# A change to a kernel

A Trainium2 kernel in raw Bass. Each change is traced through the code before it is run; then its result is given, and at the end why.

## The inputs

From the reference program:

~~~python
D_MODEL = 1024
BATCH = 1
SEQ = 1024
DEPTH = 1
HEAD_DIM = 64
RWKV_HEADS = 8
RWKV_WIDTH = RWKV_HEADS * HEAD_DIM
DECAY_LORA = 32
AAA_LORA = 32
ATTN_HEADS = 8
ATTN_WIDTH = ATTN_HEADS * HEAD_DIM
MIX_WIDTH = RWKV_WIDTH + ATTN_WIDTH
Q_RANK = 256
KV_RANK = 128
IDX_HEADS = 4
IDX_DIM = 64
TOPK_MAX = 256
Q_BLOCK = 128
NORM_EPS = 1e-6
LN_EPS = 1e-5
GN_EPS = 64e-5
SHIFT_SIZES = [RWKV_WIDTH, RWKV_WIDTH, RWKV_WIDTH, DECAY_LORA, AAA_LORA]
SHIFT_COLS = sum(SHIFT_SIZES)
IN_SIZES = [SHIFT_COLS, RWKV_WIDTH, Q_RANK, KV_RANK, IDX_DIM, IDX_HEADS, ATTN_WIDTH]
IN_COLS = sum(IN_SIZES)
SHIFT_SPLITS = np.cumsum(SHIFT_SIZES)[:-1].tolist()
IN_SPLITS = np.cumsum(IN_SIZES)[:-1].tolist()
DEPTH_2 = 2
MLA_HEADS = 4
QK_NOPE = 128
QK_ROPE = 64
V_HEAD = 128
Q_RANK_2 = 384
KV_RANK_2 = 256
ROPE_THETA = 10000.0
HG_HEADS = 4
HG_KEY = 128
HG_VAL = 128
HG_CHUNK = 64
MLA_WIDTH = MLA_HEADS * V_HEAD
HG_WIDTH = HG_HEADS * HG_VAL
HG_FDIM = HG_HEADS * HG_KEY
DENSE_FF = 2816
def setup_inputs(seed=0):
    out = dict(first_inputs(seed))
    for name, value in second_inputs(seed + 1).items():
        if name != "x":
            out[name + "_2"] = value
    return out
def setup_inputs(seed=0):
    import zlib
    import numpy as np
    out = dict(_drawn_inputs(seed))
    spreads = {}
    factors = {'k_k': 3.022,
     'kv_norm_g': 3.813,
     'kidx_g': 3.337,
     'kidx_b': 4.185,
     'q_a_norm_2': 4.445,
     'kv_a_norm_2': 3.872,
     'hg_lower_bounds_2': 6.107,
     'hg_out_norm_2': 4.143,
     'ffn_norm_2': 2.842}
    for name, (base, spread) in spreads.items():
        noise = np.random.default_rng([zlib.crc32(name.encode()), seed]).standard_normal(out[name].shape)
        drawn = base * np.exp(spread * noise) if base else spread * noise
        out[name] = __import__('jax').numpy.asarray(drawn.astype(out[name].dtype))
    for name, factor in factors.items():
        out[name] = (out[name] * factor).astype(out[name].dtype)
    return out
~~~

## The kernel

This version passes the check below. Parts that the changes do not touch are left out, as marked.

~~~python
import math
from contextlib import ExitStack
import numpy as np
import concourse.bass as bass
from concourse import mybir
F32 = mybir.dt.float32
F32R = mybir.dt.float32r
I32 = mybir.dt.int32
U32 = mybir.dt.uint32
ALU = mybir.AluOpType
ACT = mybir.ActivationFunctionType
AX = mybir.AxisListType.X
T = 1024
D = 1024
P = 128
NT = T // P
KD = D // P
HALF = 512
NEG = -1.0e30
TAKEN = -3.0e38
CH = 64
NCH = T // CH
LEVELS = 6
TOPK = 256
IDX_HEADS = 4
SLOTS = 256
NEXP = 8
NPASS = 2 * T // SLOTS + NEXP - 1
# ... lines 29 to 48 left out
    def __init__(self, eng, sem, base=0):
        self.eng, self.sem, self.base, self.n = eng, sem, base, 0
# ... lines 51 to 54 left out
class Core:
    def __init__(self, nc, dram, ctx):
        self.nc, self.dram, self.ctx = nc, dram, ctx
        self.ps = ctx.enter_context(nc.psum_tensor("ps", [P, 8, HALF], F32))
# ... lines 59 to 61 left out
    def settle(self, eng):
        eng.sem_inc(self.passed, 1)
    def c(self, name, p0=0, p1=P):
        o, w = CST[name]
        return self.cst[p0:p1, o:o + w]
    def v(self, name, j, p0=0, p1=P):
        o, _ = VEC[name]
# ... lines 69 to 79 left out
    def sb(self, name, shape, dt=F32):
        return self.stack.enter_context(self.nc.sbuf_tensor(f"{self.name}_{name}", shape, dt))
# ... lines 82 to 90 left out
def pairs(eng, count, body, first=0):
# ... lines 92 to 104 left out
    st = Stage(core, "const")
# ... lines 106 to 108 left out
        def _(sp):
            sp.dma_start(core.cst[:, :], d["constants"]).then_inc(loaded, 16)
            sp.dma_start(core.vec[:, :], d["vectors"]).then_inc(loaded, 16)
            sp.wait_ge(loaded, 32)
    st.end()
def norm_transpose(core, name, x, xT, gain, source=None):
    nc = core.nc
    st = Stage(core, name)
# ... lines 117 to 124 left out
    summed, mean, root, inverse = st.sem("summed"), st.sem("mean"), st.sem("root"), st.sem("inverse")
    scaled, turned, placed = st.sem("scaled"), st.sem("turned"), st.sem("placed")
# ... lines 127 to 130 left out
            def _(sp):
                for b in range(NT):
                    sp.dma_start(x[:, b, :], source[b * P:(b + 1) * P, :]).then_inc(loaded[b], 16)
# ... lines 134 to 183 left out
        def _(pe):
            for b in range(NT):
                pe.wait_ge(scaled, b + 1)
                if b >= 2:
                    pe.wait_ge(placed, b - 1)
                for k in range(KD):
                    last = nc.tensor.transpose(ps4[:, b % 2, k, :], xs[:, b % 2, k * P:(k + 1) * P], core.c("eye"))
                last.then_inc(turned, 1)
    st.end()
def gemm_t(core, name, weights, count, kb, xT, dest, first=0, func=ACT.Copy):
    nc = core.nc
    st = Stage(core, name)
# ... lines 196 to 198 left out
    with nc.Block(name) as block:
        @block.sync
        def _(sp):
# ... lines 202 to 207 left out
            def ahead(n, u, i):
                sp.wait_ge(product, n - 1)
                load(n, u)
            pairs(sp, count, ahead, first=2)
        @block.tensor
        def _(pe):
            def one(n, u, i):
                pe.wait_ge(loaded[u], (i + 1) * 16)
                pe.wait_ge(psum_free, n + 1)
                for k in range(kb):
                    for h in range(2):
                        last = nc.tensor.matmul(core.ps[:, 2 * u + h, :], w[:, u, k * P:(k + 1) * P],
                                                xT[:, k, h * HALF:(h + 1) * HALF], start=(k == 0), stop=(k == kb - 1))
                last.then_inc(product, 1)
            pairs(pe, count, one)
        @block.scalar
        def _(act):
            act.sem_inc(psum_free, 2)
            def one(n, u, i):
                act.wait_ge(product, n + 1)
                nc.scalar.activation(dest(n), core.ps[:, 2 * u:2 * u + 2, :].rearrange("p a n -> p (a n)"),
                                     func).then_inc(psum_free, 1)
            pairs(act, count, one)
    st.end()
def projections(core, name, weights, xT, segments):
    nc = core.nc
    st = Stage(core, name)
    raw = st.sb("raw", [P, 2, KD * P])
# ... lines 236 to 255 left out
    with nc.Block(name) as block:
        @block.sync
        def _(sp):
# ... lines 259 to 263 left out
            def ahead(n, u, i):
                sp.wait_ge(split, n - 1)
                load(n, u)
            pairs(sp, total, ahead, first=2)
        @block.tensor
        def _(pe):
            def one(n, u, seg, m, i, spilled):
# ... lines 271 to 282 left out
        def _(act):
# ... lines 284 to 290 left out
            def one(n, u, seg, m, i, spilled):
# ... lines 292 to 309 left out
        def _(dve):
            def split_block(n, u):
                dve.wait_ge(rounded, n + 1)
                nc.vector.tensor_tensor(low[:, u, :], raw[:, u, :], high[:, u, :].bitcast(F32), ALU.subtract).then_inc(split, 1)
            pairs(dve, total, lambda n, u, i: split_block(n, u))
    st.end()
def shift_tokens(core, big, small, mix):
    nc = core.nc
    st = Stage(core, "shift")
    diff = st.sb("diff", [P, 2, T])
    subtracted, first_token, step = st.sem("subtracted"), st.sem("first_token"), st.sem("step")
# ... lines 321 to 324 left out
        def _(act):
            for n, p in enumerate(blocks):
                if n >= 2:
                    act.wait_ge(step, n - 1)
                nc.scalar.activation(diff[:, n % 2, 0:1], p[:, 0:1], ACT.Copy, scale=-1.0).then_inc(first_token, 1)
        @block.gpsimd
        def _(pool):
            for n, p in enumerate(blocks):
                if n >= 2:
                    pool.wait_ge(step, n - 1)
                nc.gpsimd.tensor_tensor(diff[:, n % 2, 1:T], p[:, 0:T - 1], p[:, 1:T], ALU.subtract).then_inc(subtracted, 1)
        @block.vector
        def _(dve):
            for n, p in enumerate(blocks):
                dve.wait_ge(subtracted, n + 1)
                dve.wait_ge(first_token, n + 1)
                nc.vector.scalar_tensor_tensor(p, diff[:, n % 2, :], core.v("mu", n), p, ALU.mult, ALU.add).then_inc(step, 1)
    st.end()
def rwkv_operands(core, big, small, decay_end, bonus, rate, cum):
    nc, d = core.nc, core.dram
    st = Stage(core, "operands")
# ... lines 346 to 353 left out
    a_link, d_link, scanned, squared, rooted, products, e1, e2, e3, u1, u2, u3 = (
        st.sem(x) for x in ("a_link", "d_link", "scanned", "squared", "rooted", "products",
                            "exp_up", "exp_before", "exp_down", "used_up", "used_before", "bonus_read"))
    with nc.Block("operands") as block:
        @block.sync
        def _(sp):
            sp.dma_start(up[:, 0, :], d["w_up"]).then_inc(loaded, 16)
            sp.dma_start(up[:, 1, :], d["a_up"]).then_inc(loaded, 16)
            sp.wait_ge(loaded, 32)
# ... lines 363 to 448 left out
def rwkv_chunks(core, big, decay_end, spare):
    nc = core.nc
    st = Stage(core, "chunks")
    H = 8
    x64 = st.sb("x64", [64, 4, H, CH])
    x128 = st.sb("x128", [P, 3, 4, CH])
# ... lines 455 to 464 left out
    state = st.sb("state", [64, H, CH])
# ... lines 466 to 469 left out
    ps = core.ps
    bank = lambda b: ps[0:64, b, :].rearrange("p (h n) -> p h n", h=H)
    NL = LEVELS - 1
    with nc.Block("chunks") as block:
        @block.gpsimd
        def _(pool):
            nc.gpsimd.memset(state[:, :, :], 0.0).then_inc(s["state_new"], 1)
            with pool.Fori(0, NCH, 1) as c:
                pool.wait_ge(s["state_new"], c + 1)
                nc.gpsimd.tensor_copy(x128[:, :, :, :], big[:, 2:5, :, bass.ds(c * CH, CH)]).then_inc(s["copied_p"], 1)
# ... lines 480 to 499 left out
        def _(dve):
            with dve.Fori(0, NCH, 1) as c:
# ... lines 502 to 509 left out
                lv = core.c("level", 0, 64).rearrange("p (l n) -> p l n", l=LEVELS)
# ... lines 511 to 519 left out
                eye = core.c("eye", 0, 64)[:, 0:64].unsqueeze(1).to_broadcast([64, H, CH])
# ... lines 521 to 538 left out
        def _(pe):
            mm = nc.tensor.matmul
# ... lines 541 to 554 left out
                        last = nc.tensor.transpose(ps[0:64, 4 + j, r * P:(r + 1) * P], x128[:, j, r, :], core.c("eye"))
# ... lines 556 to 600 left out
    st = Stage(core, "rwkv_out")
# ... lines 602 to 605 left out
    sums, centred, squared, meanvar, rooted, d_link = (
        st.sem(x) for x in ("sums", "centred", "squared", "meanvar", "rooted", "d_link"))
    with nc.Block("rwkv_out") as block:
        @block.tensor
        def _(pe):
            for m, x in enumerate((Y, var)):
                if m:
                    pe.wait_ge(squared, 1)
                for j in range(4):
                    for h in range(2):
                        last = nc.tensor.matmul(core.ps[:, 2 * j + h, :], core.c("heads"),
                                                x[:, j, h * HALF:(h + 1) * HALF], start=True, stop=True)
                last.then_inc(sums, 1)
        @block.scalar
        def _(act):
            act.wait_ge(centred, 1)
            nc.scalar.activation(wide(var), wide(dev), ACT.Square).then_inc(squared, 1)
            act.wait_ge(meanvar, 1)
            nc.scalar.activation(wide(var), wide(var), ACT.Sqrt).then_inc(rooted, 1)
# ... lines 625 to 642 left out
    st = Stage(core, name)
# ... lines 644 to 646 left out
    mean_ready, centred_done, squared, sums, meansq, rooted, d_link = (
        st.sem(x) for x in ("mean_ready", "centred", "squared", "sums", "meansq", "rooted", "d_link"))
    two = lambda b: core.ps[:, b:b + 2, :].rearrange("p a n -> p (a n)")
# ... lines 650 to 668 left out
        def _(act):
            for i, g in enumerate(groups):
                if g[4]:
                    act.wait_ge(centred_done, 1)
                for b in g[0]:
                    nc.scalar.activation(sq[:, b, :], x[:, b, :], ACT.Square).then_inc(squared, 1)
            for i, g in enumerate(groups):
                act.wait_ge(meansq, i + 1)
                nc.scalar.activation(inv[:, i, :], inv[:, i, :], ACT.Sqrt).then_inc(rooted, 1)
# ... lines 678 to 697 left out
def transposed_blocks(core, name, pairs_of):
    nc = core.nc
    st = Stage(core, name)
    turned, free = st.sem("turned"), st.sem("free")
# ... lines 702 to 704 left out
        def _(pe):
            for n, g in enumerate(groups):
                if n >= 2:
                    pe.wait_ge(free, n - 1)
                for m, (_, src) in enumerate(g):
                    last = nc.tensor.transpose(core.ps[:, n % 2, m * P:(m + 1) * P], src, core.c("eye"))
                last.then_inc(turned, 1)
        @block.scalar
        def _(act):
            for n, g in enumerate(groups):
                act.wait_ge(turned, n + 1)
                for m, (dst, _) in enumerate(g):
                    last = nc.scalar.activation(dst, core.ps[:, n % 2, m * P:m * P + dst.shape[1]], ACT.Copy)
                last.then_inc(free, 1)
# ... lines 719 to 723 left out
    st = Stage(core, "index")
# ... lines 725 to 730 left out
    two = lambda b, w: core.ps[:, b:b + 2, :].rearrange("p a n -> p (a n)")[:, 0:w]
# ... lines 732 to 746 left out
        def _(act):
            for n, (b, h) in enumerate(units):
                w = (b + 1) * P
                act.wait_ge(logits, n + 1)
                if n >= 2:
                    act.wait_ge(added, n - 1)
                nc.scalar.activation(relu[:, n % 2, 0:w], two(2 * (n % 4), w), ACT.Relu).then_inc(rectified, 1)
# ... lines 754 to 781 left out
def attention(core, name, heads, copies, scores, values, masks, scale, outT):
    nc = core.nc
    st = Stage(core, name)
    masked_s = st.sb("masked", [P, 2, T])
# ... lines 786 to 794 left out
    with nc.Block(name) as block:
        @block.gpsimd
        def _(pool):
            with pool.Fori(0, heads // 2, 1) as i:
                pool.wait_ge(s["drained"], i + 1)
                for u in range(2):
                    for dst, src in copies(2 * i + u, u):
                        nc.gpsimd.tensor_copy(dst, src).then_inc(s["fetched"], 1)
# ... lines 803 to 868 left out
        def _(act):
            with act.Fori(0, heads // 2, 1) as i:
                for k in range(U + 2):
                    if k < U:
# ... lines 873 to 876 left out
                        if k >= 2:
                            act.wait_ge(s["turned"], o - 1)
                        nc.scalar.activation(probs[:, k % 2, 0:w], masked_s[:, k % 2, 0:w], ACT.Exp, bias=stat[:, k % 2, 1:2],
                                             scale=scale, accum_out=stat[:, k % 2, 2:3]).then_inc(s["exps"], 1)
                    if 1 <= k <= U:
# ... lines 882 to 884 left out
                        act.wait_ge(s["turned"], o + 1)
                        if k >= 3:
                            act.wait_ge(s["pv"], o - 1)
                        nc.scalar.activation(probsT[:, (k - 1) % 2, 0:w], wide(4, w), ACT.Copy).then_inc(s["placed"], 1)
                    if k >= 2:
# ... lines 890 to 892 left out
                        nc.scalar.activation(at(outT, 2 * i + u)[:, b * P:(b + 1) * P], core.ps[:, 6 + k % 2, 0:P],
                                             ACT.Copy).then_inc(s["stored"], 1)
    st.end()
def pair_products(core, name, dst, units, gate=None, scale=1.0, rows=P):
    nc = core.nc
    st = Stage(core, name)
    product, free = st.sem("product"), st.sem("free")
    with nc.Block(name) as block:
# ... lines 901 to 912 left out
        if gate is None:
            @block.scalar
            def _(act):
                for n in range(len(units)):
                    act.wait_ge(product, n + 1)
                    nc.scalar.activation(dst(n), ps(n), ACT.Copy, scale=scale).then_inc(free, 1)
        else:
            @block.vector
            def _(dve):
                for n in range(len(units)):
                    dve.wait_ge(product, n + 1)
                    nc.vector.tensor_tensor(dst(n), ps(n), gate(n), ALU.mult).then_inc(free, 1)
# ... lines 925 to 927 left out
    st = Stage(core, name)
# ... lines 929 to 931 left out
        def _(sp):
            for dst, src in moves:
                sp.dma_start(dst, src).then_inc(loaded, 16)
            sp.wait_ge(loaded, 16 * len(moves))
    st.end()
def product_rows(core, name, lhsT, kb, weights, n_half, dst, source=None, out=None):
    nc = core.nc
    st = Stage(core, name)
    whole = not isinstance(lhsT, tuple)
    N = n_half * kb
    raw = st.sb("raw", [P, 2, HALF])
# ... lines 943 to 949 left out
    with nc.Block(name) as block:
        @block.sync
        def _(sp):
            for n in range(N):
# ... lines 954 to 956 left out
                sp.dma_start(raw[:, n % 2, :], weights[k * P:(k + 1) * P, h * HALF:(h + 1) * HALF]).then_inc(loaded[n % 2], 16)
# ... lines 958 to 966 left out
        def _(pe):
            for n in range(N):
                h, k = divmod(n, kb)
                pe.wait_ge(split, n + 1)
                for b in range(NT):
# ... lines 972 to 978 left out
                    if k == kb - 1:
                        last.then_inc(product, 1)
                        if b == NT - 1:
                            pe.wait_ge(product, (h + 1) * NT)
                            pe.sem_inc(used, 1)
# ... lines 984 to 986 left out
        def _(act):
            for n in range(N):
# ... lines 989 to 994 left out
                nc.scalar.activation(high[:, n % 2, :], raw[:, n % 2, :], ACT.Copy).then_inc(rounded, 1)
# ... lines 996 to 1018 left out
def norm_rows(core, name, x, gain_row, out=None, source=None):
    nc = core.nc
    st = Stage(core, name)
# ... lines 1022 to 1025 left out
    loaded, summed, mean, root, inverse, normed, written = (
        st.sem(n) for n in ("loaded", "summed", "mean", "root", "inverse", "normed", "written"))
    with nc.Block(name) as block:
        @block.sync
        def _(sp):
# ... lines 1031 to 1033 left out
            sp.dma_start(gain[:, :], gain_row.to_broadcast([P, D])).then_inc(loaded, 16)
# ... lines 1035 to 1040 left out
        def _(act):
            for b in range(NT):
                if source is not None:
                    act.wait_ge(x_loaded[b], 16)
                if b:
                    act.wait_ge(summed, b)
                nc.scalar.activation(junk[:, :], x[:, b, :], ACT.Square,
                                     accum_out=stat[:, 0, b:b + 1]).then_inc(summed, 1)
# ... lines 1049 to 1051 left out
        def _(dve):
            dve.wait_ge(summed, NT)
# ... lines 1054 to 1062 left out
def rope_tables(core, table):
    nc = core.nc
    st = Stage(core, "rope")
# ... lines 1066 to 1072 left out
    with nc.Block("rope") as block:
        @block.sync
        def _(sp):
            sp.dma_start(pos_i[:, :], core.dram["positions"].to_broadcast([P, T])).then_inc(loaded, 16)
# ... lines 1077 to 1094 left out
        def _(act):
            act.wait_ge(reduced, 1)
            nc.scalar.activation(table[:, :], ang[:, :], ACT.Sin).then_inc(sines, 1)
    st.end()
def rotate(core, name, blocks, table, dst):
    nc = core.nc
    st = Stage(core, name)
    scaled, product, free = st.sem("scaled"), st.sem("product"), st.sem("free")
    with nc.Block(name) as block:
        @block.vector
        def _(dve):
            for n, x in enumerate(blocks):
                nc.vector.tensor_tensor(x, x, table[:, :], ALU.mult).then_inc(scaled, 1)
# ... lines 1108 to 1118 left out
        def _(act):
            for n, x in enumerate(blocks):
                act.wait_ge(product, n + 1)
                nc.scalar.activation(dst[0:64, n, :], core.ps[0:64, 2 * (n % 4):2 * (n % 4) + 2, :].rearrange("p a n -> p (a n)"),
                                     ACT.Copy).then_inc(free, 1)
    st.end()
def gates_of_layer(core, name, l, qk, z):
    nc = core.nc
    st = Stage(core, name)
# ... lines 1128 to 1132 left out
    with nc.Block(name) as block:
        @block.scalar
        def _(act):
            act.wait_ge(shifted, 2)
            nc.scalar.activation(low[:, 2:4, :], low[:, 0:2, :], ACT.Exp).then_inc(exps, 1)
            nc.scalar.activation(wide(qk[:, 1]), wide(z), ACT.Sigmoid, scale=-1.0).then_inc(sig, 1)
# ... lines 1139 to 1144 left out
        def _(dve):
# ... lines 1146 to 1157 left out
                link(tt(low[:, 6, :], low[:, 6, :], low[:, 2, :], ALU.subtract))
            else:
                link(tt(low[:, 6, :], low[:, 2, :], low[:, 2, :], ALU.subtract))
            link(ts(low[:, 7, :], low[:, 6, :], -1.0, 1.0, ALU.mult, ALU.add))
            dve.wait_ge(sig, 2)
            for j in range(4):
                ts(qk[:, 1, j, :], qk[:, 1, j, :], low[:, 7, j:j + 1], None, ALU.mult)
                last = ts(z[:, j, :], z[:, j, :], low[:, 7, j:j + 1], low[:, 6, j:j + 1], ALU.mult, ALU.add)
            link(last)
            link(ts(wide(z), wide(z), 1e-30, None, ALU.max))
            ts(wide(small[:, :, :]), wide(z), tiny, 1 / tiny, ALU.min, ALU.mult).then_inc(ready, 1)
            dve.wait_ge(ready, 1)
            ts(wide(z), wide(z), tiny, None, ALU.max).then_inc(ready, 1)
            dve.wait_ge(logs, 2)
            tt(wide(z), wide(z), wide(small[:, :, :]), ALU.add)
    st.end()
def gated_chunks(core, name, qk, log_decays, inputs, oT):
# ... lines 1175 to 1280 stand in the diff
    st = Stage(core, name)
    sq = st.sb("sq", [P, 4, T])
    wide = lambda x: x.rearrange("p a n -> p (a n)")
    all8 = core.ps[:, :, :].rearrange("p b n -> p (b n)")
    squared, sums, meansq, rooted, d_link = (st.sem(x) for x in ("squared", "sums", "meansq", "rooted", "d_link"))
    with nc.Block(name) as block:
        @block.scalar
        def _(act):
            nc.scalar.activation(wide(sq[:, :, :]), wide(oT), ACT.Square).then_inc(squared, 1)
            act.wait_ge(meansq, 1)
            nc.scalar.activation(wide(sq[:, :, :]), wide(sq[:, :, :]), ACT.Sqrt).then_inc(rooted, 1)
        @block.tensor
        def _(pe):
            pe.wait_ge(squared, 1)
            for j in range(4):
                for h in range(2):
                    last = nc.tensor.matmul(core.ps[:, 2 * j + h, :], core.c("ones"), sq[:, j, h * HALF:(h + 1) * HALF],
                                            start=True, stop=True)
            last.then_inc(sums, 1)
        @block.vector
        def _(dve):
            link = Links(dve, d_link)
            dve.wait_ge(sums, 1)
            nc.vector.tensor_scalar(wide(sq[:, :, :]), all8, 1.0 / P, 1e-6, ALU.mult, ALU.add).then_inc(meansq, 1)
            link(nc.vector.tensor_tensor(wide(dst), wide(dst), wide(oT), ALU.mult))
            dve.wait_ge(rooted, 1)
            link(nc.vector.reciprocal(wide(sq[:, :, :]), wide(sq[:, :, :])))
            nc.vector.scalar_tensor_tensor(wide(dst), wide(dst), gain, wide(sq[:, :, :]), ALU.mult, ALU.mult)
    st.end()
def route(core, xT, gates, slots, experts, tiles):
    nc, d = core.nc, core.dram
    st = Stage(core, "route")
# ... lines 1313 to 1318 left out
    both = st.sb("both", [P, NT, NEXP])
# ... lines 1320 to 1325 left out
    first = st.sb("first", [P, NPASS + 1])
# ... lines 1327 to 1330 left out
        st.sem(x) for x in ("loaded", "product", "d_link", "exp", "counted", "ready", "cleared", "scattered", "ranked", "diffed"))
    with nc.Block("route") as block:
        @block.sync
        def _(sp):
            sp.dma_start(rw[:, :, :], d["router"]).then_inc(loaded, 16)
# ... lines 1336 to 1347 left out
                nc.tensor.matmul(core.ps[:, 1, b * 8:b * 8 + 8], core.c("earlier"), both[:, b, :], start=(b == 0), stop=True)
# ... lines 1349 to 1352 left out
        def _(act):
            act.wait_ge(diffed, 1)
            nc.scalar.activation(g[:, 1, :], g[:, 0, :], ACT.Exp).then_inc(e_done, 1)
# ... lines 1356 to 1408 left out
        def _(pool):
            nc.gpsimd.memset(zero[:, :], 0).then_inc(cleared, 1)
            pool.wait_ge(cleared, 1)
            nc.gpsimd.dma_start(d["slot_token"].rearrange("(p n) one -> p (n one)", p=P), zero[:, :]).then_inc(scattered, 16)
# ... lines 1413 to 1421 left out
def swiglu_passes(core, name, NC, weights, out, experts=None, tiles=None, residual=None):
    nc, d = core.nc, core.dram
    st = Stage(core, name)
    NB, AHEAD = 4, 2
# ... lines 1426 to 1428 left out
    raw = st.sb("raw", [P, NB, 3, D])
# ... lines 1430 to 1441 left out
    (y_loaded, indexed, gathered, turned, x_high, x_low, rounded, split, product, silu_done, hid_made, hid_rounded, hid_split, down,
     y_copied_a, y_copied_v, written) = (
        st.sem(x) for x in ("y_loaded", "indexed", "gathered", "turned", "x_high", "x_low", "rounded", "split", "product", "silu", "hid_made",
                            "hid_rounded", "hid_split", "down", "y_scalar", "y_vector", "written"))
    ps = core.ps
    SPLIT0 = 3 * NB
    bank = lambda u, m, width: ps[:, u % 2, m * SLOTS:m * SLOTS + width]
# ... lines 1449 to 1458 left out
    def passes(eng, body, otherwise=None):
# ... lines 1460 to 1473 left out
    with nc.Block(name) as block:
        @block.sync
        def _(sp):
            def fetch(e, f, v):
                row = f if e is None else e * NC + f
                src = weights[row] if isinstance(row, int) else weights[bass.ds(row, 1)].rearrange("a p n -> p (a n)")
                sp.dma_start(raw[:, v, :, :].rearrange("p a n -> p (a n)"), src).then_inc(loaded[v], 16)
            def one_pass(j, shift, e, e_next):
                def one(f, u):
                    sp.wait_ge(split, 3 * (j * NC + f - 1) + SPLIT0)
                    over = isinstance(f, int) and f + AHEAD >= NC
                    fetch(e_next if over else e, f + AHEAD - NC if over else f + AHEAD, (u + AHEAD) % NB)
# ... lines 1486 to 1492 left out
            else:
                first = sp.value_load(experts[0:1, 0:1], min_val=0, max_val=NEXP - 1)
# ... lines 1495 to 1503 left out
        def _(pool):
            def gather(j):
# ... lines 1506 to 1511 left out
                for a in range(2):
                    nc.gpsimd.indirect_dma_start(xs[:, a, :], None, d["h_rows"],
                                                 bass.IndirectOffsetOnAxis(ap=index[:, a:a + 1], axis=0)).then_inc(gathered, 16)
                pool.wait_ge(gathered, 32 * (j + 1))
            def fetch_rows(j):
                rows = slice((j % n_pass) * SLOTS, (j % n_pass + 1) * SLOTS)
                pool.dma_start(xs[:, :, :], d["h_rows"][rows, :].rearrange("(a p) n -> p a n", p=P)).then_inc(gathered, 32)
            if not routed:
                fetch_rows(0)
                for j in range(n_pass):
                    pool.wait_ge(turned, 2 * (j + 1))
# ... lines 1523 to 1527 left out
            with pool.Fori(0, n_pass, 1) as j:
                n = pool.value_load(tiles[0:1, bass.ds(j, 1)], min_val=0, max_val=2)
                with pool.If(n > 0):
                    pool.wait_ge(turned, 2 * (j + 1))
                    gather(j + 1)
        @block.tensor
        def _(pe):
            pe.sem_inc(down, 2)
            def turn(a):
                for k in range(KD):
                    last = nc.tensor.transpose(rows_psum[:, k, :], xs[:, a, k * P:(k + 1) * P], core.c("eye"))
                last.then_inc(turned, 1)
# ... lines 1540 to 1543 left out
            def one_pass(j, width, shift):
# ... lines 1545 to 1556 left out
                def one(f, u):
# ... lines 1558 to 1585 left out
        def _(act):
            act.sem_inc(y_copied_a, 2)
# ... lines 1588 to 1600 left out
            def one_pass(j, width, shift):
                def one(f, u):
# ... lines 1603 to 1608 left out
                    nc.scalar.activation(hid_high[:, u % 2, 0:width], hid[:, u % 2, 0:width], ACT.Copy).then_inc(hid_rounded, 1)
# ... lines 1610 to 1625 left out
        def _(dve):
# ... lines 1627 to 1629 left out
            else:
                dve.sem_inc(y_copied_v, 2)
            dve.sem_inc(hid_made, 2)
            dve.sem_inc(written, 16)
            dve.sem_inc(split, SPLIT0)
# ... lines 1635 to 1638 left out
            def split_chunk(v, n):
                for t in range(3):
                    dve.wait_ge(rounded, 3 * n + t + 1)
                    nc.vector.tensor_tensor(low[:, v, t, :], raw[:, v, t, :], high[:, v, t, :].bitcast(F32), ALU.subtract).then_inc(split, 1)
# ... lines 1643 to 1646 left out
            def one_pass(j, width, shift):
                def one(f, u):
# ... lines 1649 to 1669 left out
                elif width > P:
                    for h in range(2):
                        nc.vector.tensor_copy(y[:, 1, h * HALF:(h + 1) * HALF], ps[:, 6 + h, :]).then_inc(y_copied_v, 1)
                else:
                    nc.vector.tensor_copy(y[:, 0, HALF:D], ps[:, 5, :]).then_inc(y_copied_v, 2)
            passes(dve, one_pass)
    st.end()
def combine(core, x, source, gates, slots):
    nc, d = core.nc, core.dram
    st = Stage(core, "combine")
    rows = st.sb("rows", [P, 4, D])
# ... lines 1681 to 1683 left out
    with nc.Block("combine") as block:
        @block.sync
        def _(sp):
            for b in range(NT):
                sp.dma_start(x[:, b, :], source[b * P:(b + 1) * P, :]).then_inc(loaded[b], 16)
        @block.gpsimd
        def _(pool):
            for n in range(2 * NT):
                b, k = divmod(n, 2)
                if n >= 4:
                    pool.wait_ge(added, n - 3)
                nc.gpsimd.indirect_dma_start(rows[:, n % 4, :], None, d["y_slot"],
                                             bass.IndirectOffsetOnAxis(ap=slots[:, k, b:b + 1], axis=0)).then_inc(gathered[n % 4], 16)
# ... lines 1697 to 1710 left out
        core = Core(nc, dram, ctx)
# ... lines 1712 to 1728 left out
def expert_ffn(core, source, out):
    nc, d = core.nc, core.dram
    with nc.sbuf_tensor("gates", [P, 2, NT], F32) as gates, nc.sbuf_tensor("slots", [P, 2, NT], U32) as slots, \
            nc.sbuf_tensor("experts_of", [P, NPASS + 1], U32) as experts, nc.sbuf_tensor("tiles", [P, NPASS + 1], U32) as tiles:
# ... lines 1733 to 1742 left out
def mix_layer(core, l, table, source, out, dump):
    nc, d = core.nc, core.dram
    with ExitStack() as s1:
        sb = lambda name, shape: s1.enter_context(nc.sbuf_tensor(f"{name}{l}", shape, F32))
        mixT = sb("mixT", [P, 8, T])
        with ExitStack() as s2:
            sb2 = lambda name, shape: s2.enter_context(nc.sbuf_tensor(f"{name}{l}", shape, F32))
            z = sb2("z", [P, 4, T])
            qk = sb2("qk", [P, 2, 4, T])
            inputs = as_rows(mixT[:, 0:4, :])
# ... lines 1753 to 1760 left out
            log_decays = sb2("log_decays", [P, NT, HALF])
# ... lines 1762 to 1765 left out
        with ExitStack() as s2:
            sb2 = lambda name, shape: s2.enter_context(nc.sbuf_tensor(f"{name}{l}", shape, F32))
            turned = sb2("turned", [64, 5, T])
# ... lines 1769 to 1797 left out
def first_block(core, dump):
    nc, d = core.nc, core.dram
    with nc.sbuf_tensor("index_weight", [P, NT, IDX_HEADS], F32) as weight:
# ... lines 1801 to 1818 left out
        with nc.sbuf_tensor("mixT", [P, 8, T], F32) as mixT:
# ... lines 1820 to 1827 left out
def index_attention(core, weight, mixT):
    nc, d = core.nc, core.dram
    with ExitStack() as s:
        sb = lambda name, shape: s.enter_context(nc.sbuf_tensor(name, shape, F32))
# ... lines 1832 to 1849 left out
        half = lambda x, h: x[64 * (h % 2):64 * (h % 2) + 64, h // 2, :]
# ... lines 1851 to 1862 left out
def index_weights(core, small, weight):
    nc = core.nc
    st = Stage(core, "index_w")
    turned = st.sem("turned")
    with nc.Block("index_w") as block:
        @block.tensor
        def _(pe):
            for b in range(NT):
                last = nc.tensor.transpose(core.ps[:, b // 4, (b % 4) * P:(b % 4 + 1) * P], small[:, b * P:(b + 1) * P], core.c("eye"))
            last.then_inc(turned, 1)
        @block.scalar
        def _(act):
            act.wait_ge(turned, 1)
            for b in range(NT):
                o = (b % 4) * P + 64
                nc.scalar.activation(weight[:, b, :], core.ps[:, b // 4, o:o + IDX_HEADS], ACT.Copy, scale=IDX_HEADS ** -0.5)
    st.end()
def blocks_of(w, cols=P):
    k, n = w.shape
    return np.ascontiguousarray(w.reshape(k // P, P, n // cols, cols).transpose(2, 1, 0, 3).reshape(n // cols, P, (k // P) * cols))
# ... lines 1883 to 1885 left out
def padded(w):
    return np.concatenate([w, np.zeros((w.shape[0], -w.shape[1] % P), w.dtype)], 1)
def constants():
    c = np.zeros((P, NCST), np.float32)
    p = np.arange(P)[:, None]
    q = np.arange(64)[:, None]
    def put(name, value):
        o, w = CST[name]
        value = np.asarray(value, np.float32)
        c[:value.shape[0], o:o + w] = value
    put("eye", np.eye(P))
    put("ones", np.ones((P, P)))
    put("heads", (p // 64) == (np.arange(P)[None] // 64))
    n = np.arange(64)[None]
    put("upto", q <= n)
    put("before", q < n)
    lev = [((q >> (l + 1)) == (n >> (l + 1))) & (((q >> l) & 1) == 1) & (((n >> l) & 1) == 0) for l in range(LEVELS)]
# ... lines 1903 to 1909 stand in the diff
    put("below8", np.arange(8)[:, None] < np.arange(8)[None])
    put("fold", (p % 64) == n)
    u, t = np.arange(64)[:, None], np.arange(64)[None]
    groups = []
    for l in range(LEVELS):
        mid = (t >> (l + 1) << (l + 1)) + (1 << l) - 1
        groups.append(((u > mid) & (u <= t)) | ((u > t) & (u <= mid)))
    put("spans", np.concatenate(groups + [u <= t, u > t], 1))
    put("pass", np.broadcast_to(np.arange(NPASS + 1), (P, NPASS + 1)))
    return c
def laid_out(a):
    out = {"x": a["x"][0], "constants": constants()}
    w = a["w_in"][0]
    s, g = 1600, 2112
    w_in = np.concatenate([w[:, 0:1536], w[:, 1600:2112], w[:, 2112:2368], w[:, 2368:2496], w[:, 2496:2560], w[:, 2496:2560],
                           w[:, 2564:3076], padded(np.concatenate([w[:, 1536:1600], w[:, 2560:2564]], 1))], 1)
    out["w_in"] = blocks_of(w_in)
    z = np.zeros((32, 512), np.float32)
    out["w_up"] = np.concatenate([a["w_up"][0], z], 0)
    out["a_up"] = np.concatenate([z, a["a_up"][0]], 0)
    vec = np.zeros((P, NVEC), np.float32)
    def put(name, value):
        o, wd = VEC[name]
        value = np.asarray(value).reshape(-1)
        value = np.concatenate([value, np.zeros(wd * P - value.size, value.dtype)])
        vec[:, o:o + wd] = value.reshape(wd, P).T
    for name in ("norm_g", "w0", "a0", "k_k", "k_a", "r_k", "gn_g", "gn_b", "q_norm_g", "kv_norm_g"):
        put(name, a[name][0])
    put("mu", a["mu_shift"][0])
    put("kidx_g", np.concatenate([a["kidx_g"][0]] * 2))
    put("kidx_b", np.concatenate([a["kidx_b"][0]] * 2))
    for l in range(2):
        put(f"mix{l}", a["mix_norm_2"][l])
        put(f"ffn{l}", a["ffn_norm_2"][l])
        put(f"qa{l}", a["q_a_norm_2"][l])
        put(f"kva{l}", a["kv_a_norm_2"][l])
        put(f"hgn{l}", a["hg_out_norm_2"][l])
        put(f"lb{l}", a["hg_lower_bounds_2"][l])
    inv = (10000.0 ** (-np.arange(0, 64, 2) / 64.0)).astype(np.float32)
    put("inv", np.concatenate([inv] * 4))
    out["vectors"] = vec
    out["positions"] = a["positions_2"]
    for l in range(2):
        w = a["w_in_2"][l]
        pe = w[:, 640:704]
        swap = lambda x: np.concatenate([x[:, 32:], x[:, :32]], 1)
        out[f"w_in{l}"] = blocks_of(np.concatenate([w[:, 0:640], pe, swap(pe), w[:, 704:1728], w[:, 2240:2752]], 1))
# ... lines 1957 to 1997 left out
~~~

## The check

Each version is built for the chip and then run in the instruction-level simulator with its race detector on. The run must end, and the outputs must be finite and agree with the reference within bounds. A version can fail by a data race, a semaphore race, a deadlock, NaN or inf, wrong values, a read of memory that it has not written, or a refusal by the build. The simulator fills memory that was never written with NaN and refuses most reads of bytes that still belong to an earlier tile.

## Change 1, to the kernel above

~~~diff
--- before.py
+++ after.py
@@ -1175,106 +1175,156 @@
     nc = core.nc
     st = Stage(core, name)
     H = 4
-    lv = st.sb("lv", [64, 2, HALF])
-    span = st.sb("span", [P, H, 8, CH])
-    qs = st.sb("qs", [P, H, 8, CH])
-    ks = st.sb("ks", [P, H, 8, CH])
-    prod = st.sb("prod", [64, H, 7, CH])
-    attn = st.sb("attn", [64, H, CH])
-    kt = st.sb("kt", [64, H, P])
+    decays = st.sb("decays", [64, 2, HALF])
+    value = st.sb("value", [P, 2, HALF])
+    span = st.sb("span", [P, 2, H, 8, CH])
+    qs = st.sb("qs", [P, 2, H, 8, CH])
+    ks = st.sb("ks", [P, 2, H, 8, CH])
+    prod = st.sb("prod", [P, 2, 7, CH])
+    attn = st.sb("attn", [P, 2, CH])
+    kt = st.sb("kt", [P, 2, P])
     state = st.sb("state", [P, H, P])
-    names = ("fetched", "state_new", "summed", "span_exp", "q_ready", "k_ready", "raw", "k_end", "products", "masked", "attn_ready",
-             "turned", "k_rows", "o_ready", "o_stored")
+    names = ("decays_in", "value_in", "state_new", "summed", "span_exp", "q_ready", "k_ready", "raw", "k_end", "products", "masked",
+             "attn_ready", "turned", "k_rows", "o_ready", "o_stored")
     s = {x: st.sem(x) for x in names}
     ps = core.ps
-    last_cum = span[:, :, 6, CH - 1:CH]
+    half = lambda h: slice(64 * (h // 2), 64 * (h // 2) + 64)
+    o_psum = ps[:, 6, 256:512].rearrange("p (h n) -> p h n", h=H)
+    def skewed(eng, ahead, behind):
+        def step(n, u, i):
+            ahead(n, u, i)
+            behind(n - 1, 1 - u, i - (1 - u))
+        ahead(0, 0, 0)
+        step(1, 1, 0)
+        pairs(eng, NCH, step, first=2)
+        behind(NCH - 1, 1, NCH // 2 - 1)
     with nc.Block(name) as block:
         @block.gpsimd
         def _(pool):
             nc.gpsimd.memset(state[:, :, :], 0.0).then_inc(s["state_new"], H)
-            def one(n, u, i):
-                pool.wait_ge(s["state_new"], (n + 1) * H)
-                for m, rows in enumerate((log_decays, inputs)):
-                    nc.gpsimd.tensor_copy(lv[:, m, :], rows[64 * u:64 * u + 64, bass.ds(i, 1), :].rearrange("p b n -> p (b n)"))\
-                        .then_inc(s["fetched"], 1)
-                pool.wait_ge(s["fetched"], 2 * (n + 1))
-                cols = bass.ds(n * CH, CH)
-                nc.gpsimd.tensor_copy(ks[:, :, 6, :], qk[:, 1, :, cols]).then_inc(s["raw"], 1)
-                nc.gpsimd.tensor_copy(qs[:, :, 7, :], qk[:, 0, :, cols]).then_inc(s["raw"], 1)
+            def ahead(n, u, i):
+                if not isinstance(n, int) or n >= 2:
+                    pool.wait_ge(s["summed"], n - 1)
+                rows = slice(64 * u, 64 * u + 64)
+                nc.gpsimd.tensor_copy(decays[:, u, :], log_decays[rows, bass.ds(i, 1), :].rearrange("p b n -> p (b n)"))\
+                    .then_inc(s["decays_in"], 1)
+                pool.wait_ge(s["decays_in"], n + 1)
+            def behind(n, u, i):
                 pool.wait_ge(s["span_exp"], n + 1)
+                if not isinstance(n, int) or n >= 1:
+                    pool.wait_ge(s["o_ready"], n)
                 core.settle(pool)
-                nc.gpsimd.tensor_tensor(ks[:, :, 7, :], span[:, :, 7, :], qk[:, 1, :, cols], ALU.mult).then_inc(s["k_end"], 1)
-            pairs(pool, NCH, one)
+                nc.gpsimd.tensor_tensor(ks[:, u, :, 7, :], span[:, u, :, 7, :], qk[:, 1, :, bass.ds(n * CH, CH)], ALU.mult)\
+                    .then_inc(s["k_end"], 1)
+                pool.wait_ge(s["k_end"], n + 1)
+                rows = slice(64 * u, 64 * u + 64)
+                for m in range(2):
+                    nc.gpsimd.tensor_copy(value[64 * m:64 * m + 64, u, :], inputs[rows, bass.ds(i, 1), :].rearrange("p b n -> p (b n)"))\
+                        .then_inc(s["value_in"], 1)
+                    pool.wait_ge(s["value_in"], 2 * n + m + 1)
+            skewed(pool, ahead, behind)
+        @block.tensor
+        def _(pe):
+            mm = nc.tensor.matmul
+            pe.sem_inc(s["o_ready"], 1)
+            def ahead(n, u, i):
+                pe.wait_ge(s["decays_in"], n + 1)
+                if not isinstance(n, int) or n >= 1:
+                    pe.wait_ge(s["span_exp"], n)
+                core.settle(pe)
+                for h in range(H):
+                    last = mm(ps[:, h, :], decays[:, u, h * P:(h + 1) * P], core.c("spans", 0, 64), start=True, stop=True)
+                last.then_inc(s["summed"], 1)
+            def behind(n, u, i):
+                pe.wait_ge(s["q_ready"], n + 1)
+                pe.wait_ge(s["k_ready"], n + 1)
+                pe.wait_ge(s["raw"], 2 * (n + 1))
+                core.settle(pe)
+                for h in range(H):
+                    for l in range(7):
+                        last = mm(ps[half(h), 4 + h % 2, l * CH:(l + 1) * CH], ks[:, u, h, l, :], qs[:, u, h, l if l < 6 else 7, :],
+                                  start=True, stop=True)
+                last.then_inc(s["products"], 1)
+                pe.wait_ge(s["k_end"], n + 1)
+                core.settle(pe)
+                for h in range(H):
+                    last = mm(ps[half(h), 6, (h % 2) * P:(h % 2 + 1) * P], ks[:, u, h, 7, :], core.c("eye"), start=True, stop=True)
+                last.then_inc(s["turned"], 1)
+                pe.wait_ge(s["k_rows"], n + 1)
+                pe.wait_ge(s["value_in"], 2 * (n + 1))
+                pe.wait_ge(s["state_new"], (n + 1) * H)
+                core.settle(pe)
+                for h in range(H):
+                    mm(ps[:, 7, h * P:(h + 1) * P], kt[half(h), h % 2, :], value[half(h), u, h * P:(h + 1) * P], start=True, stop=True)
+                pe.wait_ge(s["attn_ready"], n + 1)
+                if not isinstance(n, int) or n >= 1:
+                    pe.wait_ge(s["o_stored"], n)
+                core.settle(pe)
+                for h in range(H):
+                    mm(o_psum[:, h, :], state[:, h, :], qs[:, u, h, 6, :], start=True, stop=False)
+                    last = mm(o_psum[:, h, :], value[half(h), u, h * P:(h + 1) * P], attn[half(h), h % 2, :], start=False, stop=True)
+                last.then_inc(s["o_ready"], 1)
+            skewed(pe, ahead, behind)
         @block.scalar
         def _(act):
-            def one(n, u, i):
+            def ahead(n, u, i):
+                cols = bass.ds(n * CH, CH)
+                if not isinstance(n, int) or n >= 2:
+                    act.wait_ge(s["o_ready"], n)
+                    act.wait_ge(s["state_new"], n * H)
+                    act.wait_ge(s["k_end"], n - 1)
+                nc.scalar.activation(ks[:, u, :, 6, :], qk[:, 1, :, cols], ACT.Copy).then_inc(s["raw"], 1)
+                nc.scalar.activation(qs[:, u, :, 7, :], qk[:, 0, :, cols], ACT.Copy).then_inc(s["raw"], 1)
                 act.wait_ge(s["summed"], n + 1)
-                nc.scalar.activation(span[:, :, :, :].rearrange("p h l n -> p (h l n)"),
+                nc.scalar.activation(span[:, u, :, :, :].rearrange("p h l n -> p (h l n)"),
                                      ps[:, 0:4, :].rearrange("p a n -> p (a n)"), ACT.Exp).then_inc(s["span_exp"], 1)
+            def behind(n, u, i):
                 act.wait_ge(s["turned"], n + 1)
-                nc.scalar.activation(kt[:, :, :], ps[0:64, 4, :].rearrange("p (h n) -> p h n", h=H), ACT.Copy).then_inc(s["k_rows"], 1)
                 act.wait_ge(s["o_ready"], n + 1)
-                nc.scalar.activation(oT[:, :, bass.ds(n * CH, CH)], ps[:, 5, 0:256].rearrange("p (h n) -> p h n", h=H),
-                                     ACT.Copy).then_inc(s["o_stored"], 1)
-            pairs(act, NCH, one)
+                nc.scalar.activation(kt[:, :, :], ps[:, 6, 0:256].rearrange("p (h n) -> p h n", h=2), ACT.Copy).then_inc(s["k_rows"], 1)
+                act.wait_ge(s["o_ready"], n + 2)
+                nc.scalar.activation(oT[:, :, bass.ds(n * CH, CH)], o_psum, ACT.Copy).then_inc(s["o_stored"], 1)
+            skewed(act, ahead, behind)
         @block.vector
         def _(dve):
-            def one(n, u, i):
+            def scores(n, u, i):
+                dve.wait_ge(s["products"], n + 1)
+                if not isinstance(n, int) or n >= 1:
+                    dve.wait_ge(s["attn_ready"], n)
+                nc.vector.tensor_tensor(prod[:, :, :, :], ps[:, 4:6, :].rearrange("p h (l n) -> p h l n", l=8)[:, :, 0:7],
+                                        core.c("decaylevel").rearrange("p (l n) -> p l n", l=7).unsqueeze(1)
+                                        .to_broadcast([P, 2, 7, CH]), ALU.mult).then_inc(s["masked"], 1)
+                dve.wait_ge(s["masked"], n + 1)
+                dve.wait_ge(s["o_ready"], n + 1)
+                nc.vector.tensor_reduce(attn[:, :, :], prod[:, :, :, :].rearrange("p h l n -> p h n l"), AX, ALU.add)\
+                    .then_inc(s["attn_ready"], 1)
+            def factors(n, u, i):
                 cols = bass.ds(n * CH, CH)
                 dve.wait_ge(s["span_exp"], n + 1)
+                if not isinstance(n, int) or n >= 2:
+                    dve.wait_ge(s["o_ready"], n)
                 for h in range(H):
                     q = qk[:, 0, h:h + 1, cols].to_broadcast([P, 7, CH])
-                    last = nc.vector.tensor_tensor(qs[:, h, 0:7, :], span[:, h, 0:7, :], q, ALU.mult)
+                    last = nc.vector.tensor_tensor(qs[:, u, h, 0:7, :], span[:, u, h, 0:7, :], q, ALU.mult)
                 last.then_inc(s["q_ready"], 1)
                 for h in range(H):
                     k = qk[:, 1, h:h + 1, cols].to_broadcast([P, 6, CH])
-                    last = nc.vector.tensor_tensor(ks[:, h, 0:6, :], span[:, h, 0:6, :], k, ALU.mult)
+                    last = nc.vector.tensor_tensor(ks[:, u, h, 0:6, :], span[:, u, h, 0:6, :], k, ALU.mult)
                 last.then_inc(s["k_ready"], 1)
-                dve.wait_ge(s["products"], n + 1)
-                nc.vector.tensor_tensor(prod[:, :, :, :], ps[0:64, 0:4, :].rearrange("p h (l n) -> p h l n", l=8)[:, :, 0:7],
-                                        core.c("decaylevel", 0, 64).rearrange("p (l n) -> p l n", l=7).unsqueeze(1)
-                                        .to_broadcast([64, H, 7, CH]), ALU.mult).then_inc(s["masked"], 1)
-                dve.wait_ge(s["masked"], n + 1)
-                nc.vector.tensor_reduce(attn[:, :, :], prod[:, :, :, :].rearrange("p h l n -> p h n l"), AX, ALU.add)                    .then_inc(s["attn_ready"], 1)
-                dve.wait_ge(s["o_ready"], n + 1)
+            def advance(n, u, i):
+                dve.wait_ge(s["o_ready"], n + 2)
                 for h in range(H):
-                    nc.vector.scalar_tensor_tensor(state[:, h, :], state[:, h, :], last_cum[:, h, :],
-                                                   ps[:, 6, h * P:(h + 1) * P], ALU.mult, ALU.add).then_inc(s["state_new"], 1)
-            pairs(dve, NCH, one)
-        @block.tensor
-        def _(pe):
-            mm = nc.tensor.matmul
-            def one(n, u, i):
-                pe.wait_ge(s["fetched"], 2 * (n + 1))
-                core.settle(pe)
-                for h in range(H):
-                    last = mm(ps[:, h, :], lv[:, 0, h * P:(h + 1) * P], core.c("spans", 0, 64), start=True, stop=True)
-                last.then_inc(s["summed"], 1)
-                pe.wait_ge(s["q_ready"], n + 1)
-                pe.wait_ge(s["k_ready"], n + 1)
-                pe.wait_ge(s["raw"], 2 * (n + 1))
-                pe.wait_ge(s["k_end"], n + 1)
-                core.settle(pe)
-                for h in range(H):
-                    for l in range(7):
-                        last = mm(ps[0:64, h, l * CH:(l + 1) * CH], ks[:, h, l, :], qs[:, h, l if l < 6 else 7, :], start=True, stop=True)
-                last.then_inc(s["products"], 1)
-                for h in range(H):
-                    last = nc.tensor.transpose(ps[0:64, 4, h * P:(h + 1) * P], ks[:, h, 7, :], core.c("eye"))
-                last.then_inc(s["turned"], 1)
-                pe.wait_ge(s["k_rows"], n + 1)
-                core.settle(pe)
-                for h in range(H):
-                    last = mm(ps[:, 6, h * P:(h + 1) * P], kt[:, h, :], lv[:, 1, h * P:(h + 1) * P], start=True, stop=True)
-                pe.wait_ge(s["attn_ready"], n + 1)
-                core.settle(pe)
-                for h in range(H):
-                    mm(ps[:, 5, h * CH:(h + 1) * CH], state[:, h, :], qs[:, h, 6, :], start=True, stop=False)
-                    last = mm(ps[:, 5, h * CH:(h + 1) * CH], lv[:, 1, h * P:(h + 1) * P], attn[:, h, :], start=False, stop=True)
-                last.then_inc(s["o_ready"], 1)
-                pe.wait_ge(s["o_stored"], n + 1)
-                pe.wait_ge(s["state_new"], (n + 2) * H)
-            pairs(pe, NCH, one)
+                    nc.vector.scalar_tensor_tensor(state[:, h, :], state[:, h, :], span[:, u, h, 6, CH - 1:CH],
+                                                   ps[:, 7, h * P:(h + 1) * P], ALU.mult, ALU.add).then_inc(s["state_new"], 1)
+            def step(n, u, i):
+                scores(n - 1, 1 - u, i - (1 - u))
+                factors(n, u, i)
+                advance(n - 1, 1 - u, i - (1 - u))
+            factors(0, 0, 0)
+            step(1, 1, 0)
+            pairs(dve, NCH, step, first=2)
+            scores(NCH - 1, 1, NCH // 2 - 1)
+            advance(NCH - 1, 1, NCH // 2 - 1)
     st.end()
 def head_norm_gate(core, name, oT, gain, dst):
     nc = core.nc
@@ -1903,7 +1953,7 @@
     put("level", np.concatenate(lev, 1))
     put("restart", np.broadcast_to((np.arange(T) % CH != 0), (P, T)))
     put("causal", np.where(np.arange(T)[None] - (T - P) <= p, 0.0, NEG))
-    put("decaylevel", np.concatenate([x.T for x in lev] + [q == n], 1))
+    put("decaylevel", np.tile(np.concatenate([x.T for x in lev] + [q == n], 1), (2, 1)))
     put("earlier", p < np.arange(P)[None])
     put("iota8", np.broadcast_to(np.arange(8), (P, 8)))
     put("tok", p + P * np.arange(8)[None])
~~~

### Trace

1. Hunks in order.
 - Buffers: `lv` splits into `decays [64,2,512]` and `value [P,2,512]`. `span`, `qs` and `ks` gain a parity axis. `prod`, `attn` and `kt` put heads 0,1 on partitions 0-63 and heads 2,3 on 64-127.
 - Semaphores: `fetched` becomes `decays_in` and `value_in`. `o_ready` starts at 1.
 - `skewed` runs `ahead(n)` and then `behind(n-1)`.
 - Pool: decays are copied ahead; k_end and two value copies run behind.
 - PE: sums go to banks 0-3, products to 4-5, turned keys to bank 6 columns 0:256, o to bank 6 columns 256:512, the state update to bank 7.
 - ACT: takes over the raw copies, and keeps Exp, kt and oT.
 - DVE: scores, factors, advance.
 - Constant: `decaylevel` is tiled to 128 rows.

2. Indices. `step(1,1,0)` calls `behind(0,0,0)`. With u=0, i=1, n=2 it calls `behind(1,1,0)`; with u=1, n=3, `behind(2,0,1)`. The tail is `behind(15,1,7)`, so each chunk runs once, if `pairs` (left out) gives n=2i+u as its uses suggest. The Python-int guards only skip waits for chunks 0 and 1.

3. Is the algebra intact? A product has lhsT `ks[:,u,h,l,:]` [128,64] and lands at `half(h)`, bank 4+h%2, 448 columns. The mask view `ps[:,4:6,:]` is [P,2,7,64], and both mask halves are filled by `np.tile(...,(2,1))`. Turned: ks^T @ eye gives [64,128], the rows of k. All 128 partitions and 256 columns are written before ACT reads them. State update: kt [64,128] with value [64,128] gives [128,128]. The o product adds state^T qs and value^T attn, both operands on `half(h)`. Column 63 of span row 6 is still the decay. The values agree with the old form.

4. Operand legality. Matmul outputs start at 0 or 64, and K=64 operands start together at 0 or 64. Pool touches only SBUF. The DVE mask product and the advance each have one PSUM tensor input. The widest output is 512 fp32, one bank. Nothing is refused here.

5. Accumulation bits. In bank 6 each head's `start=True` state product is followed directly by its `start=False` value product, so no other start falls inside a group. A later start clears bits and leaves data, by the Trainium skill's PSUM page. Finished heads survive.

6. Decays and banks 0-3. Pool refills a decays slot at n after `summed` n-1, so chunk n-2 has been read. PE writes sums n after `span_exp` n, so chunk n-1 has been evacuated. For n=2 these values are 1 and 2, both correct.

7. Can ACT overwrite a live span, qs or ks at n=2? It waits `o_ready` 2 (initial 1 plus chunk 0), `state_new` 8 (memset 4 plus advance of chunk 0), and `k_end` 1. PE, DVE and Pool readers of chunk 0 are all covered. At n=15 the values are 15, 60 and 14, the same relation.

8. DVE factors at n wait `o_ready` n, which covers chunk n-2. ACT writes qs row 7 and ks row 6, DVE writes qs 0:7 and ks 0:6, and Pool writes ks row 7: disjoint rows. Pool's `behind(n)` waits `o_ready` n, covering chunk n-2 for ks row 7 and value. At n=1 the initial 1 meets it, and slot 1 has no earlier reader.

9. Products and attn. PE overwrites banks 4-5 for n+1 after `q_ready` n+2. DVE increments that after scores(n), whose mask product was already awaited through `masked`. The reduce waits `o_ready` n+1, so PE has read attn n-1. prod is protected by `attn_ready` n.

10. kt, state, o. ACT rewrites kt after `o_ready` n+1, so chunk n-1's update is over. PE writes bank 7 after `state_new` (n+1)*4, after the previous advance has read it. Advance waits `o_ready` n+2, after chunk n's o product has read state. PE rewrites o after `o_stored` n. Each order holds.

11. Cycle of waits? For trip n+1: Pool needs summed n-1, PE sums need decays, ACT Exp needs sums, PE products of n need old factors. ACT's kt needs turned n; DVE runs scores n, then factors n+1, whose Exp ACT issued before kt. PE then forms o n, and ACT stores while DVE advances. ACT's next ahead needs that advance, which needs nothing later from ACT. At the start, DVE factors(0) precede everything, and advance(0) waits o_ready 2. At the tail PE's `behind(15)` has scores(15), kt(15) and advance(14). No cycle. Each of the stage's own semaphores has one incrementing engine, except `state_new`, whose memset precedes the first advance through PE's wait for 4.

12. Bank 6 sharing. ACT reads o(n) at columns 256:512 after `o_ready` n+2. Is PE's turned(n+1) at columns 0:256 held back? Its waits are `q_ready`, `k_ready`, `raw` and `k_end` n+2; none follows `o_stored` n+1. The bytes are disjoint, but the bank and partitions are the same, and the PSUM page makes that a collision when accesses coincide. Between them PE runs four 512-column fp32 sums and 28 product matmuls: at least 0.85 us at 216 ns each for the sums alone, against (172+256)/1.2, about 357 ns, for ACT. Coincidence would need ACT delayed; ACT is normally parked on that very wait. No semaphore closes this, only timing.

13. Bank 7 row tiles. Head 1 of the update uses input partitions 0-63 and head 2 uses 64-127, back to back, both writing all partitions of bank 7. The same PSUM page warns that different row tiles in one bank can collide on silicon. Columns are disjoint, and one engine issues them in order. In o, a K=128 product stands between the halves. This is a silicon hazard; whether the check models it cannot be read from the code.

14. Space. Old buffers: 40,960 bytes per partition. New: 4096+4096+3*16384+3584+512+1024+2048 = 64,512, a growth of 23,552. The printed outer tensors mixT, z, qk and log_decays take 98,304. The constants and left-out allocations prevent a full total, but about 45 KiB remains before them.

15. Weighing. All byte-level dependencies, counts and shapes close. The open places found are bank-level: turned(n+1) against the oT read of bank 6, and the row tiles in bank 7. The first is separated by more than twice ACT's duration in any ordinary schedule; if the detector judges banks by order alone, a race report would come first. The riskiest new access at byte level is ACT's reuse of span at n, closed by `act.wait_ge(s["state_new"], n * H)` with the `k_end` wait. The forecast is a pass, with a PSUM bank conflict as the main alternative.

Verdict before the run: it passes the check (chance of passing: 62 in 100).

### Result

The version failed with a data race.

~~~text
PsumBankConflict: PSUM bank conflict (core 0): PE WRITE(ps) and the earlier PE WRITE(ps) both use PSUM bank 7, partitions 0-31, and nothing orders them: the earlier instruction is PE instruction #7332 and engine PE is only synchronized with PE instructions through #7330. PSUM collision: two Tensor Engine matmuls from different row tiles (stationary operands at SBUF partitions 0 and 64, tiling mode 64x128) write the same PSUM bank quadrant (partitions 0-127 and 0-127) without ordering. The PE array runs different row tiles of one tiling mode concurrently; on trn2 this is NRT error 1004 (PSUM_COLLISION) at 4 or more fp32 columns per matmul and silently wrong sums at 1-2 columns.
Prior Instruction I-6351 :  PE Matmult out=[dt.float32@ps_set+3712:[[4096, 128], [1, 128]]] in=[dt.float32@gated0_value_set+128:[[1024, 64], [1, 128]], dt.float32@gated0_kt_set+128:[[256, 64], [1, 128]]] start_tensor_calc=True stop_tensor_calc=True tile_size=(64, 128) tile_position=(0, 0) 
Current Instruction I-6352 :  PE Matmult out=[dt.float32@ps_set+3840:[[4096, 128], [1, 128]]] in=[dt.float32@gated0_value_set+65792:[[1024, 64], [1, 128]], dt.float32@gated0_kt_set+16384:[[256, 64], [1, 128]]] start_tensor_calc=True stop_tensor_calc=True tile_size=(64, 128) tile_position=(64, 0) 
~~~

## Trying a fix

Step 13 found it: I-6351 is head 1's update (row tile 0), I-6352 head 2's (row tile 64), both in bank 7. A completion wait must divide the halves, likewise in o. Step 12's bank 6 gap needs `o_stored` awaited before the turned keys.

~~~diff
--- before.py
+++ after.py
@@ -1186,5 +1186,5 @@
     state = st.sb("state", [P, H, P])
     names = ("decays_in", "value_in", "state_new", "summed", "span_exp", "q_ready", "k_ready", "raw", "k_end", "products", "masked",
-             "attn_ready", "turned", "k_rows", "o_ready", "o_stored")
+             "attn_ready", "turned", "k_rows", "o_ready", "o_stored", "low_rows")
     s = {x: st.sem(x) for x in names}
     ps = core.ps
@@ -1247,4 +1247,6 @@
                 last.then_inc(s["products"], 1)
                 pe.wait_ge(s["k_end"], n + 1)
+                if not isinstance(n, int) or n >= 1:
+                    pe.wait_ge(s["o_stored"], n)
                 core.settle(pe)
                 for h in range(H):
@@ -1256,12 +1258,20 @@
                 core.settle(pe)
                 for h in range(H):
-                    mm(ps[:, 7, h * P:(h + 1) * P], kt[half(h), h % 2, :], value[half(h), u, h * P:(h + 1) * P], start=True, stop=True)
+                    if h == 2:
+                        pe.wait_ge(s["low_rows"], 2 * n + 1)
+                        core.settle(pe)
+                    last = mm(ps[:, 7, h * P:(h + 1) * P], kt[half(h), h % 2, :], value[half(h), u, h * P:(h + 1) * P], start=True, stop=True)
+                    if h == 1:
+                        last.then_inc(s["low_rows"], 1)
                 pe.wait_ge(s["attn_ready"], n + 1)
-                if not isinstance(n, int) or n >= 1:
-                    pe.wait_ge(s["o_stored"], n)
                 core.settle(pe)
                 for h in range(H):
+                    if h == 2:
+                        pe.wait_ge(s["low_rows"], 2 * (n + 1))
+                        core.settle(pe)
                     mm(o_psum[:, h, :], state[:, h, :], qs[:, u, h, 6, :], start=True, stop=False)
                     last = mm(o_psum[:, h, :], value[half(h), u, h * P:(h + 1) * P], attn[half(h), h % 2, :], start=False, stop=True)
+                    if h == 1:
+                        last.then_inc(s["low_rows"], 1)
                 last.then_inc(s["o_ready"], 1)
             skewed(pe, ahead, behind)
~~~

`low_rows` rises twice a chunk, so its waits for 2n+1 and 2n+2 follow head 1's completion in bank 7 and in bank 6. The moved `o_stored` wait asks only for chunk n-1's store, which needs earlier PE work, so no cycle arises. Risks are one more semaphore, further `passed` increments in left-out code, and a fault that the early stop hid. The byte-level orders close, so a pass is likelier. Chance of passing: 80 in 100.

The patched version passed the check.

The run confirms the patched version as a whole; it was not run on a chip. The wait between heads 1 and 2 cures the bank 7 fault. The wait in o and the moved `o_stored` wait were not tested alone. "A completion wait must divide the halves" is too strong: one row tile or separate banks would do. In o a K=128 product stands between the halves, but nothing here shows that it orders them for the check, so that wait stays.

## Why change 1 failed

The deciding rule stands in the message and in the Trainium skill's PSUM page: different row tiles may not write one bank and quadrant at the same time, and software must order them. Disjoint columns do not help. Before the change `kt` and the value rows of `lv` lay on partitions 0-63 for all four heads, so the updates shared one row tile.

A chip can meet this fault: the page measured error 1004 for such pairs at four or more fp32 columns, and these have 128.

The trace in hindsight. Step 13 found the pair and the rule, then set it aside as a "silicon hazard" whose modelling "cannot be read from the code"; step 15 forecast a pass. What was left unchecked is whether anything orders h=1 before h=2. "One engine issues them in order" is no defence, since the skill's TensorE page says such matmuls run concurrently, and the check counts PSUM bank conflicts as races.

Step 4 passed K=64 operands at 0 and 64 without asking about the shared bank. Step 12 saw that no semaphore holds turned(n+1) back from the oT read of bank 6, and left the pair to timing, which orders nothing. That second fault is likely real, though no run reached a message for it. In the patched version `pe.wait_ge(s["o_stored"], n)` precedes the turned matmuls and supplies the order.

Step 14's totals of 40,960 and 64,512 bytes and the growth of 23,552 stand. Its remainder is off: from about 208 KiB usable (about 212,800 bytes), 98,304 and 64,512 leave about 50,000 bytes, which is about 49 KiB and not about 45. That slip did not affect the result.

To carry over. When a change moves matmul operands onto partition halves, list the row tile and the PSUM bank and quadrants of every matmul that may run beside another; two row tiles of one tiling mode writing one bank and quadrant need an order between them, whatever their columns.
